# A change to a kernel

A Trainium2 kernel in Tile. Each change is traced through the code before it is run; then its result is given, and at the end why.

## The inputs

From the reference program:

~~~python
D_MODEL = 1024
BATCH = 1
SEQ = 1024
DEPTH = 1
PLE_DIM = 256
NORM_EPS = 1e-6
S5_WIDTH = 512
S5_GROUP = 16
S5_GROUPS = S5_WIDTH // S5_GROUP
S5_STATE = 64
S5_DT_MIN = 1e-3
S5_DT_MAX = 1e-1
LRU_WIDTH = 1280
LRU_HEADS = 10
LRU_HEAD_DIM = LRU_WIDTH // LRU_HEADS
LRU_C = 8.0
CONV_WIDTH = 4
IN_SPLITS = (
    S5_WIDTH,
    2 * S5_WIDTH,
    2 * S5_WIDTH + LRU_WIDTH,
    2 * S5_WIDTH + 2 * LRU_WIDTH,
    2 * S5_WIDTH + 2 * LRU_WIDTH + D_MODEL,
)
IN_COLS = 2 * S5_WIDTH + 2 * LRU_WIDTH + 2 * D_MODEL
kernel_name = 'hybrid_s5_rglru_gated_parallel'
~~~

The reference program's inputs, by name, type and shape:

~~~text
x: float32 [1, 1024, 1024]
p: float32 [1, 1, 1024, 256]
g_pre: float32 [1, 1024]
w_in: float32 [1, 1024, 5632]
s5_a_re: float32 [1, 32, 64]
s5_a_im: float32 [1, 32, 64]
s5_log_dt: float32 [1, 32]
s5_b_re: float32 [1, 32, 64, 16]
s5_b_im: float32 [1, 32, 64, 16]
s5_c_re: float32 [1, 32, 16, 64]
s5_c_im: float32 [1, 32, 16, 64]
s5_d: float32 [1, 512]
w_glu: float32 [1, 512, 1024]
w_bs: float32 [1, 512, 1024]
conv_w: float32 [1, 4, 1280]
conv_b: float32 [1, 1280]
lru_w_a: float32 [1, 10, 128, 128]
lru_b_a: float32 [1, 1280]
lru_w_x: float32 [1, 10, 128, 128]
lru_b_x: float32 [1, 1280]
lru_lambda: float32 [1, 1280]
w_bl: float32 [1, 1280, 1024]
w_out: float32 [1, 1024, 1024]
g_post: float32 [1, 1024]
w_ple: float32 [1, 256, 1024]
w_ple_gate: float32 [1, 1024, 1024]
~~~

## The kernel

This version passes the check below. Parts that the changes do not touch are left out, as marked.

~~~python
import math
from contextlib import ExitStack
import concourse.bass as bass
import concourse.tile as tile
from concourse import mybir
from concourse._compat import with_exitstack
from concourse.masks import make_identity
F32 = mybir.dt.float32
F32R = mybir.dt.float32r
I32 = mybir.dt.int32
AF = mybir.ActivationFunctionType
ALU = mybir.AluOpType
PSUM = bass.MemoryType.PSUM
DRAM = bass.MemoryType.DRAM
P = 128
NT = 1024
HT = 512
ND = 8
NS = 4
NL = 10
EPS = 1e-6
MAGIC = 12582912.0
# ... lines 23 to 25 left out
TWO_PI = (6.28125, 0.0019340515136718750, 1.2552365660667419e-06, -4.6957524e-10)
CPAR = (("g_pre", 8), ("g_post", 8), ("lam", 10), ("b_a", 10), ("b_x", 10), ("conv_b", 10), ("conv_w", 40))
SPAR = (("a_re", 48), ("a_im", 48), ("log_dt", 48), ("d_skip", 32), ("b", 1024), ("c", 1024))
F_ROWS = (0, 1, 4, 2, 5, 3, 6, 7)
PAIRS = (30, 32, 34)
def weight_plan():
    blocks, quads, light = [], [], set()
    def chunk(names):
        first = len(blocks)
        blocks.extend(names)
        return (first, len(names))
    def cut(c):
        for o in range(0, c[1], 4):
            quads.append(("plain", c, o, min(4, c[1] - o)))
    def col(name, m, ks):
        return [(name, k, m) for k in ks]
    def plain(names):
        for o in range(0, len(names), 8):
            cut(chunk(names[o:o + 8]))
# ... lines 45 to 61 left out
    def gated(m, head):
        c = chunk(col("w_in", m, range(ND)))
        quads.append(("plain", c, 0, 4))
        if head >= 0:
            plain([("w_a", head, 0), ("w_x", head, 0)])
        quads.append(("plain", c, 4, 4))
# ... lines 68 to 90 left out
    def outs(m, ks):
        cut(chunk(col("w_out", m, ks) + col("w_out", m + 2, ks)))
# ... lines 93 to 107 left out
BLOCKS, QUADS, LIGHT = weight_plan()
FIRST = ("O2",)
def chunk_users():
    last, begun = {}, {}
    for i, q in enumerate(QUADS):
        for c in q[1:2] if q[0] == "plain" else q[1:3]:
            if q[0] in FIRST or q[0] == "plain" and q[2] == 0:
                begun[c] = i
            last[begun[c], c] = i
    return last
LAST = chunk_users()
class Weights:
    RING = 6
    RAW = 4
    BY_DMA = ("w_bs", "w_out", "w_ple_gate")
    def __init__(self, ctx, tc, src):
        self.nc = tc.nc
        self.src = src
        self.rawp = ctx.enter_context(tc.tile_pool(name="wraw", bufs=self.RAW))
        self.tmp = ctx.enter_context(tc.tile_pool(name="wtmp", bufs=1))
        self.ring = ctx.enter_context(tc.tile_pool(name="wring", bufs=self.RING))
# ... lines 129 to 137 left out
    def load(self, c):
        if c[1] == 2:
            t = self.tmp.tile([P, 2 * P], F32, tag="rawg", name=f"wraw{self.loads}")
        else:
            t = self.rawp.tile([P, 8 * P], F32, tag="raw", name=f"wraw{self.loads}")
        self.loads += 1
        self.nc.sync.dma_start(t[:, :c[1] * P], self.src[:, c[0] * P:(c[0] + c[1]) * P])
        return t
    def fetch(self, upto):
        while self.fetched <= min(upto, len(QUADS) - 1):
            q = QUADS[self.fetched]
            need = 2 if q[0] in FIRST else 1 if q[0] == "plain" and q[2] == 0 else 0
            small = need == 1 and q[1][1] == 2
            live = self.live[small] = [i for i in self.live[small] if i >= len(self.done) - len(self.owed)]
            if need + len(live) > (1 if small else self.RAW):
                return
            for c in q[1:1 + need]:
                live.append(LAST[self.fetched, c])
                self.raws[c] = self.load(c)
            self.fetched += 1
    def sum(self, upto):
        G = self.nc.gpsimd
        while len(self.ready) <= min(upto, len(QUADS) - 1):
# ... lines 161 to 164 left out
            light = q[1] in LIGHT
            if q[0] == "O2" and len(self.done) < i:
                return
            def add(name, a, b, op, into=None):
                if into is None:
                    s[name] = self.tmp.tile([P, HT], F32, tag=name, name=f"w{name}_{i}")
                else:
                    s[name] = s[into]
                (self.nc.vector if light else G).tensor_tensor(s[name], s[a], s[b], op)
# ... lines 174 to 189 left out
    def make(self, upto):
        nc = self.nc
        while len(self.done) <= min(upto, len(QUADS) - 1):
# ... lines 193 to 195 left out
            t = self.ring.tile([P, 2, 4, P], F32R, tag="q", name=f"wq{i}")
# ... lines 197 to 199 left out
            q = QUADS[i]
            if q[0] in ("plain", "A22") and (q[1] in LIGHT or BLOCKS[q[1][0]][0] in self.BY_DMA
                                             and i < len(QUADS) - 2 * ND):
                nc.scalar.activation(lo, src, AF.Copy, scale=-1.0)
                nc.gpsimd.dma_start(lo.bitcast(F32), src, accum_op=ALU.add)
# ... lines 205 to 207 left out
    def lows(self, upto):
        while self.owed and self.owed[0][0] <= upto:
            _, lo, src, hi = self.owed.pop(0)
            self.nc.vector.tensor_tensor(lo, src, hi.bitcast(F32), ALU.subtract)
    def next(self):
        self.make(self.pos)
        self.lows(self.pos)
        t = self.done[self.pos]
        n = QUADS[self.pos][3]
        self.pos += 1
        return [(t[:, 0, b, :], t[:, 1, b, :]) for b in range(n)]
    def ahead(self, held=1):
        n = self.pos + self.RING - 1 - held
        self.make(n)
        self.lows(n - 1)
        self.fetch(n + 8)
        self.sum(n + 2)
# ... lines 225 to 235 left out
):
    nc = tc.nc
    V, S, G, T = nc.vector, nc.scalar, nc.gpsimd, nc.tensor
    const = ctx.enter_context(tc.tile_pool(name="const", bufs=1))
    dram = ctx.enter_context(tc.tile_pool(name="dram", bufs=1, space=DRAM))
    px = ctx.enter_context(tc.tile_pool(name="px", bufs=2, space=PSUM))
    wide_ctx = ExitStack()
    pw2 = wide_ctx.enter_context(tc.tile_pool(name="pw2", bufs=3, space=PSUM))
    W = Weights(ctx, tc, w)
    pages = ctx.enter_context(tc.tile_pool(name="pages", bufs=1))
    page_pool = {i: pages for i in range(14)}
    def page(i, name, dt=F32R):
        return page_pool[i].tile([P, 2 * NT], dt, tag=f"pg{i}", name=name)
    ple_d = dram.tile([ND, P, NT], F32, name="ple_d")
    sgl_d = dram.tile([ND, P, NT], F32, name="sgl_d")
    sgs_d = dram.tile([ND, P, NT], F32, name="sgs_d")
    sil_d = dram.tile([NS, P, NT], F32, name="sil_d")
    ms_d = dram.tile([ND, P, NT], F32, name="ms_d")
    u_d = dram.tile([NS, 8, 16, 8, P], F32, name="u_d")
    y_d = dram.tile([NS, 8, 8, 16, P], F32, name="y_d")
    pt_d = dram.tile([2, 8, 32 * P], F32, name="pt_d")
    h_d = dram.tile([ND, P, NT], F32, name="h_d")
    def cst(shape, name, value=None, dt=F32):
        t = const.tile(shape, dt, name=name)
        if value is not None:
            V.memset(t, value)
        return t
# ... lines 263 to 277 left out
    HALF = [slice(0, HT), slice(HT, NT)]
    def split(hi, lo, src, eng=None):
        S.activation(hi, src, AF.Copy)
        (eng or V).tensor_tensor(lo, src, hi.bitcast(F32), ALU.subtract)
    def three(ps, wb, xb, start, stop, more=False, xl_last=False):
        (wh, wl), (xh, xl) = wb, xb
        T.matmul(ps, wh, xh, start=start, stop=False, skip_group_check=more)
        for a, b in ((wl, xh), (wh, xl)) if xl_last else ((wh, xl), (wl, xh)):
            T.matmul(ps, a, b, start=False, stop=stop and a is (wh if xl_last else wl), skip_group_check=more)
    def wide(name):
        return pw2.tile([P, NT], F32, tag="pw2", name=name)
    def bank(name):
        return pp.tile([P, HT], F32, tag="pp", name=name)
    bg = []
    def tick():
        for g in list(bg):
            if next(g, bg) is bg:
                bg.remove(g)
    def drain():
        while bg:
            tick()
    def plain(nk, rhs, name, halves=(0, 1), wblocks=None):
# ... lines 300 to 311 left out
    def two(nk, rhs, name, pre=lambda k: None, ps=None):
# ... lines 313 to 327 left out
        return ps
    def rows(rhs, name, nk=ND, between=lambda q: False):
        ps = wide(f"ps_{name}")
        k, held = 0, 1
        while k < nk:
            W.ahead(held)
            for wb in W.next():
                for h in range(2):
                    three(ps[:, HALF[h]], wb, rhs(k, h), k == 0, k == nk - 1)
                k += 1
                if k % 2 == 0:
                    tick()
            held = 1 + bool(between(k // 4 - 1))
        return ps
    def tok_rstd(v, ssqs, n, name, res, diag):
        nch = n // P
        ps = px.tile([P, HT], F32, tag="px", name=f"pst_{name}")
# ... lines 345 to 361 left out
        for h in range(n // HT):
            pb = px.tile([P, HT], F32, tag="px", name=f"psb_{name}_{h}")
# ... lines 364 to 398 left out
    def weave(*gens):
        gens = list(gens)
        while gens:
            for g in list(gens):
                if next(g, weave) is weave:
                    gens.remove(g)
            yield
    def quarter(t):
        return t.rearrange("p (k n) -> p k n", n=HT)
    tc.swap_default_side()
    edge = ctx.enter_context(tc.tile_pool(name="edge", bufs=1))
    edge.tile([P, 120], F32, name="edge")
    s5x = ExitStack()
    sk = s5x.enter_context(tc.tile_pool(name="sk", bufs=1))
    pctx = ExitStack()
    prob = pctx.enter_context(tc.tile_pool(name="prob", bufs=1))
    pro = pctx.enter_context(tc.tile_pool(name="pro", bufs=1))
    x_half = [pool.tile([P, 4, NT], F32, name=f"xt{i}") for i, pool in enumerate((pro, prob))]
    def xt(k, s=slice(0, NT)):
        return x_half[k // 4][:, k % 4, s]
    def two_rows(i, name, dt=F32):
        return page(i, name, dt).rearrange("p (k n) -> p k n", k=2)
# ... lines 421 to 426 left out
    NPAR = sum(n for _, n in SPAR)
    NPT = NPAR - 2048
    pt = scratch[:, :NPT]
    braw = page(7, "braw", F32)
    ET = mybir.EngineType
    ctx.enter_context(tc.manual_schedule(engines={ET.PE, ET.DVE, ET.Activation, ET.Pool}))
    sgn = sk.tile([P, 1], F32, name="sgn")
    bb = sk.tile([P, 512], F32, name="bb")
    d_skip = sk.tile([16, 32], F32, name="d_skip")
    r8 = sk.tile([P, 16], F32, name="r8")
    sinp = sk.tile([P, 160], F32, name="sinp")
    cosp = sk.tile([P, 160], F32, name="cosp")
    pw = sk.tile([P, 2, 9, 32], F32, name="pw")
    toep = sk.tile([P, 4, P], F32, name="toep")
    tq = sk.tile([P, 4, 32], F32, name="tq")
# ... lines 442 to 444 left out
    warm = px.tile([P, HT], F32, tag="px", name="warm")
    for _ in range(8):
        T.matmul(warm[:, :P], ones, ones, start=True, stop=True)
    def load_x(ks):
        for k in ks:
            nc.sync.dma_start(xt(k), x[k * P:(k + 1) * P, :])
# ... lines 451 to 463 left out
    def weights(upto):
        W.make(upto)
        W.lows(upto)
# ... lines 467 to 474 left out
    def g32(t):
        return t.rearrange("p (g c) -> p g c", g=32)
    pw_r, pw_i = pw[:, 0], pw[:, 1]
    bb_1 = g32(bb)
    def s5_params():
        used = [NPT]
        def take(n):
            used[0] += n
            assert used[0] <= 2 * NT
            return scratch[:, used[0] - n:used[0]]
# ... lines 485 to 492 left out
        ex1, _ = yield from pexp(take, ex_in, 58)
# ... lines 494 to 498 left out
            V.tensor_scalar(z, el, 2.0, None, ALU.add)
            yield
            V.reciprocal(z, z)
            yield
            V.tensor_tensor(z, z, el, ALU.mult)
            yield
            V.tensor_tensor(z2, z, z, ALU.mult)
            yield
            V.tensor_scalar(lg, z2, 1.0 / 19.0, None, ALU.mult)
            for n in (17, 15, 13, 11, 9, 7, 5, 3):
                yield
                V.scalar_tensor_tensor(lg, lg, 1.0 / n, z2, ALU.add, ALU.mult)
            yield
            V.scalar_tensor_tensor(lg, lg, 1.0, z, ALU.add, ALU.mult)
            V.tensor_scalar(z2, cp["lam"], -1.0, 0.0, ALU.mult, ALU.max)
            yield
            V.scalar_tensor_tensor(lg, lg, 2.0, z2, ALU.mult, ALU.add)
            yield
            V.tensor_scalar(sp8, lg, 8.0, None, ALU.mult)
            V.tensor_scalar(nsp8, lg, -8.0, None, ALU.mult)
        ex2 = []
        def magnitude():
            mg_in = take(48)
            V.tensor_tensor(mg_in, pv["a_re"], dt, ALU.mult)
            yield
            V.tensor_scalar(mg_in[:, 32:48], mg_in[:, 32:48], 8.0, None, ALU.mult)
            yield
            ex2.extend((yield from pexp(take, mg_in, 48)))
        yield from weave(softplus(), magnitude())
        mag, em1 = (t[:, 0:32] for t in ex2)
        V.tensor_copy(r8, ex2[0][:, 32:48])
        yield "exp"
        yield
        ph = take(160)
        V.tensor_tensor(ph[:, 0:48], pv["a_im"], dt, ALU.mult)
        for m in range(7):
            V.tensor_scalar(ph[:, 16 * m + 48:16 * m + 64], ph[:, 32:48], 8.0 * 2 ** m, None, ALU.mult)
        yield
        kq, sn, cs, cosm = (take(160) for _ in range(4))
        V.tensor_scalar(kq, ph, 1.0 / (2.0 * math.pi), MAGIC, ALU.mult, ALU.add)
        V.tensor_scalar(kq, kq, MAGIC, None, ALU.subtract)
        for c in TWO_PI:
            V.scalar_tensor_tensor(ph, kq, -c, ph, ALU.mult, ALU.add)
        V.tensor_scalar(ph, ph, 3.1415925, -3.1415925, ALU.min, ALU.max)
        S.activation(sn, ph, AF.Sin, scale=0.5)
        S.activation(cs, ph, AF.Sin, scale=-0.5, bias=halfpi)
        yield
        V.scalar_tensor_tensor(sinp, sn, 2.0, cs, ALU.mult, ALU.mult)
        V.scalar_tensor_tensor(cosm, sn, -2.0, sn, ALU.mult, ALU.mult)
        V.tensor_scalar(cosp, cosm, 1.0, None, ALU.add)
        yield "trig"
        G.memset(pw_r[:, 0, :], 1.0)
        G.memset(pw_i[:, 0, :], 0.0)
        G.tensor_tensor(pw_r[:, 1, :], mag, cosp[:, 0:32], ALU.mult)
        G.tensor_tensor(pw_i[:, 1, :], mag, sinp[:, 0:32], ALU.mult)
        for n in (1, 2, 4):
            yield
            br = pw_r[:, n:n + 1, :].to_broadcast([P, n, 32])
            bi = pw_i[:, n:n + 1, :].to_broadcast([P, n, 32])
            ar, ai = pw_r[:, 1:1 + n, :], pw_i[:, 1:1 + n, :]
            dr, di = pw_r[:, 1 + n:1 + 2 * n, :], pw_i[:, 1 + n:1 + 2 * n, :]
            t = tq[:, :n, :]
            G.tensor_tensor(t, ai, bi, ALU.mult)
            G.tensor_tensor(dr, ar, br, ALU.mult)
            G.tensor_tensor(dr, dr, t, ALU.subtract)
            G.tensor_tensor(t, ai, br, ALU.mult)
            G.tensor_tensor(di, ar, bi, ALU.mult)
            G.tensor_tensor(di, di, t, ALU.add)
        yield
        nr, den, zr, zi, tz = (take(32) for _ in range(5))
        lr, li = pv["a_re"][:, :32], pv["a_im"][:, :32]
        ni = pw_i[:, 1, :]
        G.tensor_tensor(nr, mag, cosm[:, 0:32], ALU.mult)
        G.tensor_tensor(nr, nr, em1, ALU.add)
        G.tensor_tensor(den, lr, lr, ALU.mult)
        G.tensor_tensor(tz, li, li, ALU.mult)
        G.tensor_tensor(den, den, tz, ALU.add)
        yield "den"
        V.reciprocal(den, den)
        yield
        G.tensor_tensor(zr, nr, lr, ALU.mult)
        G.tensor_tensor(tz, ni, li, ALU.mult)
        G.tensor_tensor(zr, zr, tz, ALU.add)
        G.tensor_tensor(zr, zr, den, ALU.mult)
        yield
        G.tensor_tensor(zi, ni, lr, ALU.mult)
        G.tensor_tensor(tz, nr, li, ALU.mult)
        G.tensor_tensor(zi, zi, tz, ALU.subtract)
        G.tensor_tensor(zi, zi, den, ALU.mult)
        def wide(t, sign):
            if sign:
                s_ = take(32)
                G.tensor_tensor(s_, t, sgn.to_broadcast([P, 32]), ALU.mult)
                t = s_
            return t.unsqueeze(2).to_broadcast([P, 32, 16])
        yield
        pzt = page(3, "pzt", F32)
        pz, pt_ = (pzt[:, 512 * i:512 * i + 512].rearrange("p (r j g) -> p r j g", r=2, j=8) for i in range(2))
        z_r, z_i = (t.unsqueeze(1).to_broadcast([P, 8, 32]) for t in (zr, zi))
        rv, iv = (t[:, 7::-1, :] for t in (pw_r, pw_i))
        def powers_zoh():
            V.tensor_tensor(pz[:, 0], rv, z_r, ALU.mult)
            V.tensor_tensor(pt_[:, 0], iv, z_i, ALU.mult)
            V.tensor_tensor(pz[:, 0], pz[:, 0], pt_[:, 0], ALU.subtract)
            V.tensor_tensor(pz[:, 1], rv, z_i, ALU.mult)
            V.tensor_tensor(pt_[:, 1], iv, z_r, ALU.mult)
            V.tensor_tensor(pz[:, 1], pz[:, 1], pt_[:, 1], ALU.add)
            V.tensor_tensor(pz[:, 1], pz[:, 1], sgn.unsqueeze(2).to_broadcast([P, 8, 32]), ALU.mult)
        turned.extend((powers_zoh, pzt))
        yield
        b1, b2, bt = (g32(braw[:, 512 * j:512 * j + 512]) for j in range(3))
        zrb, zis = wide(zr, False), wide(zi, True)
        G.tensor_tensor(bb_1, b1, zrb, ALU.mult)
        G.tensor_tensor(bt, b2, zis, ALU.mult)
        G.tensor_tensor(bb_1, bb_1, bt, ALU.subtract)
    turned = []
    def turn():
        pzt = turned[1]
        ps = px.tile([P, HT], F32, tag="px", name="pwT")
        for n in range(4):
            T.transpose(ps[:, n * P:(n + 1) * P], pzt[:, n * P:(n + 1) * P], ident)
        pzs = pzt[:, 1024:1536]
        S.activation(pzs, ps, AF.Copy)
        nc.sync.dma_start(pt_d.rearrange("r (h q) (g n) -> (q g) (r h) n", h=2, n=P),
                          pzs.rearrange("p (m n) -> p m n", n=P))
    cosv = cosp[:, 32:].rearrange("p (m i) -> p m i", m=8)
    sinv = sinp[:, 32:].rearrange("p (m i) -> p m i", m=8)
    e_tab = {}
    def s5_ladders():
        t = page(6, "etab", F32)
        e1 = t[:, :512].rearrange("p (r i n) -> p r i n", r=2, i=16)
        e2 = t[:, 512:768].rearrange("p (r i n) -> p r i n", r=2, i=16)
        tm = t[:, 768:1024].rearrange("p (r i n) -> p r i n", r=2, i=16)
        e_tab[1], e_tab[2] = e1, e2
        for e, m0, steps in ((e1, 1, 4), (e2, 5, 3)):
            V.memset(e[:, 0, :, 0:1], 1.0)
            V.memset(e[:, 1, :, 0:1], 0.0)
            for m in range(steps):
                n = 1 << m
                er, ei = (v[:, m0 + m, :].unsqueeze(1).unsqueeze(3).to_broadcast([P, 2, 16, n]) for v in (cosv, sinv))
                src, dst, t_ = e[:, :, :, 0:n], e[:, :, :, n:2 * n], tm[:, :, :, :n]
                V.tensor_tensor(dst, src, er, ALU.mult)
                V.tensor_tensor(t_, src, ei, ALU.mult)
                V.tensor_tensor(dst[:, 0], dst[:, 0], t_[:, 1], ALU.subtract)
                V.tensor_tensor(dst[:, 1], dst[:, 1], t_[:, 0], ALU.add)
                if m % 2:
                    yield
    prep = s5_params()
    def prep_all(n):
        for i, at in enumerate(prep):
            if at == "trig":
                bg.append(s5_ladders())
            if i % n == n - 1:
                yield
    adds = []
    def square(k):
        sq = sqs[k % 2][:, k // 2 % 2] if k else ssq
        if k in (1, 3):
            (V if k == 1 else G).tensor_tensor(sq, xt(k), xt(k), ALU.mult)
        else:
            S.activation(sq, xt(k), AF.Square)
        if k:
            adds.append(sq)
    def add_squares(left):
        while len(adds) > left:
            V.tensor_tensor(ssq, ssq, adds.pop(0), ALU.add)
    rb = []
    ssqs = [ssq]
    stats = tok_rstd(pro.tile([P, 4 * ND], F32, name="rs_pre"), ssqs, NT, "pre", rb, sdp[:, 1])
    hq = {}
    def hplain(k, h):
        hi, lo = hq[f"B{1 + k // 4}{1 + h}"]
        return hi[:, k % 4, :], lo[:, k % 4, :]
    def h_hi(k):
        for h in range(2):
            xs = xt(k, HALF[h])
            V.scalar_tensor_tensor(xs, xs, gpre[:, k:k + 1], rb[h], ALU.mult, ALU.mult)
            S.activation(hplain(k, h)[0], xs, AF.Copy)
    def h_lo(k):
        for h in range(2):
            hi, lo = hplain(k, h)
            (G if h and k else V).tensor_tensor(lo, xt(k, HALF[h]), hi.bitcast(F32), ALU.subtract)
        nc.sync.dma_start(h_d[k], xt(k))
    def h_pages(names):
        for n, i0 in names:
            hq[n] = [quarter(page(i0 + j, f"h{n}{j}")) for j in range(2)]
    rows_ps = []
    def evict(m):
        sb = ple_sb[m // 2][:, m % 2]
        S.activation(sb, rows_ps[m], AF.Copy)
        nc.sync.dma_start(ple_d[m], sb)
    A, E, Q = square, evict, weights
    plan = {0: ((A, 0), (A, 1)),
            1: ((Q, 1), (E, 0), (A, 2), (A, 3)),
            2: ((A, 4), (Q, 2), (E, 1), (A, 5)),
            3: ((A, 6), (E, 2), (A, 7)),
            4: ((Q, 3), (E, 3)),
            5: ((E, 4), (Q, 4)),
            6: ((E, 5), (Q, 5), (Q, 6)),
            7: ()}
    for m in range(ND):
        if m % 2 == 0:
            wb = W.next()
        ps = wide(f"ps_ple{m}")
        rows_ps.append(ps)
        for k in range(2):
            for h in range(2):
                three(ps[:, HALF[h]], wb[2 * (m % 2) + k], (p_hi[:, k, HALF[h]], p_lo[:, k, HALF[h]]), k == 0, k == 1,
                      xl_last=m == 0)
            if k == 0 and m == 7:
                next(stats)
        if m == 5:
            next(stats)
            next(stats)
        for f, a in plan[m]:
            f(a)
            if f is square:
                add_squares(1)
        if m == 3:
            add_squares(0)
        W.fetch(9)
    h_pages((("B11", 0), ("B12", 10)))
    h_hi(0)
    evict(6)
    h_lo(0)
    evict(7)
    h_hi(1)
    nc.sync.dma_start(braw[:, :1024], spar[:, NPT:NPT + 1024])
    S.activation(d_skip, pt[:16, NPT - 32:], AF.Copy)
    def u_half(m, h, ps, up):
        up = up.rearrange("p (j k) -> p j k", j=8)
        S.activation(up.rearrange("p j k -> p k j"), ps.rearrange("p (k j) -> p k j", j=8), AF.Copy)
        nc.sync.dma_start(u_d[m].rearrange("g c j k -> (g c) j k")[:, :, 64 * h:64 * h + 64], up)
    ups = quarter(page(9, "ups", F32))
    us = [wide(f"ps_u{t}") for t in range(3)]
    wbs = [W.next() for _ in range(3)]
    def u_col(t, k, wb):
        for h in range(2):
            three(us[t][:, HALF[h]], wb[k % 4], hplain(k, h), k == 0, k == ND - 1)
    for k in range(4):
        if k == 2:
            h_pages((("B21", 4), ("B22", 12)))
        if k:
            h_hi(k + 1)
            h_lo(k)
            W.make(6 + k)
            W.lows(5 + k)
        for t in range(3):
            u_col(t, k, wbs[t])
    for k in (4, 5, 6):
        h_hi(k + 1)
        h_lo(k)
    W.lows(9)
    h_lo(7)
    bg.append(prep_all(7))
    for t in range(3):
        wb = W.next()
        for k in range(4, ND):
            u_col(t, k, wb)
            if k % 2:
                W.ahead()
                tick()
        for h in range(2):
            up = ups[:, 2 * t + h, :] if t < 2 else pro.tile([P, HT], F32, tag=f"up{h}", name=f"up{h}")
            u_half(t, h, us[t][:, HALF[h]], up)
    pctx.close()
    ev = s5x.enter_context(tc.tile_pool(name="ev", bufs=2))
    wk = s5x.enter_context(tc.tile_pool(name="wk", bufs=1))
    cc = wk.tile([P, 2, 512], F32, tag="cc", name="cc")
    nc.sync.dma_start(cc, spar[:, NPT + 1024:].rearrange("p (r n) -> p r n", r=2))
    c_1, c_2 = (g32(cc[:, i]) for i in range(2))
    s5 = {}
    def s5_table(hb):
        tt = wk.tile([P, 2, 2, P], F32, tag="tt", name=f"tt{hb}", bufs=2)
        s5["tt", hb] = tt
        sb = wk.tile([P, 2, 2, P], F32, tag="sb", name=f"sb{hb}")
        for i in range(2):
            e1 = e_tab[1][:, :, 2 * hb + i].unsqueeze(2).to_broadcast([P, 2, 8, 16])
            e2 = e_tab[2][:, :, 2 * hb + i]
            for r, t in ((0, tt), (1, sb)):
                V.tensor_tensor(t[:, :, i].rearrange("p r (a b) -> p r a b", b=16),
                                e2[:, r].unsqueeze(1).unsqueeze(3).to_broadcast([P, 2, 8, 16]), e1, ALU.mult)
            yield
        V.tensor_tensor(tt[:, 0], tt[:, 0], sb[:, 1], ALU.subtract)
        V.tensor_tensor(tt[:, 1], tt[:, 1], sb[:, 0], ALU.add)
        yield
    wload = {}
    def s5_load(hb):
        if hb > 7:
            return
        t = page(2 + hb % 2, f"wn{hb}", F32).rearrange("p (s r n) -> p s r n", s=2, r=2)
        for r in range(2):
            nc.sync.dma_start(t[:, 0, r],
                              pt_d[r, :, HT * hb:HT * hb + HT].unsqueeze(0).to_broadcast([16, 8, HT]))
        nc.sync.dma_start(
            t[:, 1].rearrange("p r n -> p (r n)"),
            sbt[:, NT * hb:NT * hb + NT].unsqueeze(1).to_broadcast([16, 8, NT]))
        U = wk.tile([P, 4, P], F32, tag="U", name=f"U{hb}", bufs=2)
        nc.sync.dma_start(U, u_d[hb // 2][4 * (hb % 2):4 * (hb % 2) + 4].rearrange("g c j k -> (c j) g k"))
        wload[hb] = t, U
    def powers(t, hb, sl):
        return t[:, sl, 4 * hb:4 * hb + 4].rearrange("p d g -> p g d").unsqueeze(3)
    def s5_out_weights(hb):
        if hb == 0:
            G.tensor_tensor(cc[:, 0], cc[:, 0], sgn.to_broadcast([P, 512]), ALU.mult)
        ca = wk.tile([P, 4, 9, 16], F32, tag="ca", name=f"ca{hb}", bufs=2)
        s5["ca", hb] = ca
        t9 = wk.tile([P, 576], F32, tag="kt", name=f"t9_{hb}").rearrange("p (g d c) -> p g d c", g=4, d=9)
        pr, pi = (powers(t, hb, slice(0, 9)).to_broadcast([P, 4, 9, 16]) for t in (pw_r, pw_i))
        c1, c2 = (t[:, 4 * hb:4 * hb + 4, :].unsqueeze(2).to_broadcast([P, 4, 9, 16]) for t in (c_1, c_2))
        G.tensor_tensor(ca, pr, c1, ALU.mult)
        G.tensor_tensor(t9, pi, c2, ALU.mult)
        G.tensor_tensor(ca, ca, t9, ALU.subtract)
    def s5_main(hb, table, before):
        b, i0, g0 = hb // 2, 2 * hb, 4 * (hb % 2)
        ta = wk.tile([P, 2, 2, P], F32, tag="ta", name=f"ta{hb}")
        tb = wk.tile([P, 2, 2, P], F32, tag="tb", name=f"tb{hb}")
        tt = s5["tt", hb]
        ca = s5["ca", hb]
        wn, U = wload.pop(hb)
        V.tensor_tensor(wn[:, 0], wn[:, 0], wn[:, 1], ALU.mult)
        win = wn[:, 0, 0].rearrange("p (g n) -> p g n", g=4)
        V.tensor_tensor(wn[:, 0, 0], wn[:, 0, 0], wn[:, 0, 1], ALU.subtract)
        dd = wk.tile([16, 4, 16], F32, tag="dd", name=f"dd{hb}")
        G.tensor_tensor(
            dd, ident[:16, :16].unsqueeze(1).to_broadcast([16, 4, 16]),
            d_skip[:, 4 * hb:4 * hb + 4].unsqueeze(2).to_broadcast([16, 4, 16]), ALU.mult)
        yield
        before()
        s5_load(hb + 1)
        if hb == 7:
            h_load(2, "T2", "B22")
        kt = wk.tile([P, 576], F32, tag="kt", name=f"kt{hb}")[:16, :HT].rearrange("p (g m) -> p g m", g=4)
        ps = px.tile([P, HT], F32, tag="px", name=f"pkt{hb}")
        for g in range(4):
            T.matmul(ps[32 * g:32 * g + 16, :P], bb_1[:, 4 * hb + g, :],
                     ca[:, g, 0:8, :].rearrange("p d c -> p (d c)"), start=True, stop=True, tile_position=(0, 32 * g))
        pin = px.tile([P, 2, 2, P], F32, tag="px", name=f"pin{hb}")
        for g in range(4):
            T.matmul(pin[:, g // 2, g % 2, :], win[:, g, :], U[:, g, :], start=True, stop=True)
        for g in range(4):
            S.activation(kt[:, g, :], ps[32 * g:32 * g + 16, :P], AF.Copy)
        V.tensor_tensor(kt[:, :, 0:16], kt[:, :, 0:16], dd, ALU.add)
        for j in range(8):
            nc.sync.dma_start(toep[j::8, :, 16 * j:P], kt[:, :, 0:P - 16 * j])
        if hb == 7:
            h_load(6, "T4", "B21")
        next(table, None)
        yield
        pq = wk.tile([P, 4, P], F32, tag="pq", name=f"pq{hb}").rearrange("p (r i) n -> p r i n", r=2)
        for g2 in range(2):
            for r in range(2):
                S.activation(pq[64 * g2:64 * g2 + 64, r], pin[64 * r:64 * r + 64, :, g2, :], AF.Copy)
        q = wk.tile([P, 2, 2, P], F32, tag="q", name=f"q{hb}")
        cosb = tt[:, 0].unsqueeze(1).to_broadcast([P, 2, 2, P])
        sinb = tt[:, 1].unsqueeze(1).to_broadcast([P, 2, 2, P])
        V.tensor_tensor(ta, pq, cosb, ALU.mult)
        V.tensor_tensor(tb, pq, sinb, ALU.mult)
        V.tensor_tensor(q[:, 0], ta[:, 0], tb[:, 1], ALU.add)
        V.tensor_tensor(q[:, 1], ta[:, 1], tb[:, 0], ALU.subtract)
        if hb < 7:
            s5_out_weights(hb + 1)
        yield
        for r in range(2):
            for i in range(2):
                V.tensor_tensor_scan(q[:, r, i], r8[:, i0 + i:i0 + i + 1].to_broadcast([P, P]), q[:, r, i], 0.0,
                                     ALU.mult, ALU.add)
        next(table, None)
        e = P - 1
        V.tensor_tensor(ta, q, cosb, ALU.mult)
        V.tensor_tensor(tb, q, sinb, ALU.mult)
        yield
        V.memset(q[:, :, :, 0:1], 0.0)
        for g2 in range(2):
            s = slice(64 * g2, 64 * g2 + 64)
            V.tensor_tensor(q[:64, :, g2, 1:], ta[s, 0, :, :e], tb[s, 1, :, :e], ALU.subtract)
            V.tensor_tensor(q[64:, :, g2, 1:], ta[s, 1, :, :e], tb[s, 0, :, :e], ALU.add)
        next(table, None)
        yield
        def finish():
            for _ in table:
                pass
            ysb = wk.tile([P, 4, P], F32, tag="ysb", name=f"ysb{hb}")
            ps = px.tile([P, HT], F32, tag="px", name=f"py{hb}")
            for g in range(4):
                o_ = ps[:, g * P:(g + 1) * P]
                T.matmul(o_, toep[:, g, :], U[:, g, :], start=True, stop=False)
                T.matmul(o_, ca[:, g, 1:9, :].rearrange("p d c -> p (d c)"), q[:, g // 2, g % 2, :],
                         start=False, stop=True)
            S.activation(ysb.rearrange("p g k -> p (g k)"), ps, AF.Gelu_apprx_tanh)
            for g in range(4):
                nc.sync.dma_start(y_d[b][:, g0 + g], ysb[:, g])
        return finish
    def s5_all():
        for _ in prep:
            yield
        turned[0]()
        yield
        yield
        turn()
        yield
        s5_load(0)
        h_load(7, "T1", "B12")
        yield from s5_table(0)
        h_load(8, "T3", "B11")
        yield
        s5_out_weights(0)
        before = lambda: None
        for hb in range(8):
            if hb == 6:
                bg.append(t_early())
            before = yield from s5_main(hb, s5_table(hb + 1) if hb < 7 else iter(()), before)
        yield
        before()
    def light(wm, dst, silu, tile, **kw):
        ps = rows(hplain, f"L{wm}", **kw)
        t = tile(f"sg_{wm}")
        S.activation(t, ps, AF.Sigmoid)
        if silu:
            V.tensor_tensor(t, t, ps, ALU.mult)
        if dst is not None:
            nc.sync.dma_start(dst, t)
        return t
    def ev_tile(name):
        return ev.tile([P, NT], F32, tag="c", name=name)
    u3 = rows(hplain, "u3")
    def u_last():
        up = ev_tile("up3")
        for h in range(2):
            u_half(3, h, u3[:, HALF[h]], up[:, HALF[h]])
        yield
    lf = {}
    lop = {"T2": [3, 14], "T1": [9, 16], "T3": [17, 2], "T4": [7, 8]}
    def lpage(n, i):
        lop[n][i] = quarter(page(lop[n][i], f"l{n}{i}"))
    def t_low(n):
        for k in range(4):
            V.tensor_tensor(lop[n][1][:, k, :], lf[n][:, k], lop[n][0][:, k, :].bitcast(F32), ALU.subtract)
    def t_high(n):
        lpage(n, 0)
        for k in range(4):
            S.activation(lop[n][0][:, k, :], lf[n][:, k], AF.Copy)
    def t_subs(n, a, b):
        for k in range(4):
            V.tensor_tensor(lf[n][:, k], lf[a][:, k], lf[b][:, k], ALU.subtract)
            if k % 2:
                yield
    def t_early():
        yield from t_subs("T1", "T1", "T3")
        while "T2" not in lf:
            yield
        yield
        yield
        yield from t_subs("T2", "T2", "T1")
        t_high("T2")
        t_high("T1")
    def h_load(i, t, n):
        lf[t] = quarter(page(i, f"f{t}", F32))
        for k in range(4):
            nc.sync.dma_start(lf[t][:, k], h_d[4 * (n[1] == "2") + k][:, HALF[n[2] == "2"]])
    bg.append(u_last())
    bg.append(s5_all())
    for m in range(2):
        light(4 + m, sil_d[m], True, ev_tile)
    for m in range(ND):
        light(36 + m, sgl_d[m], False, ev_tile)
    for m in range(PAIRS[0] - 28):
        light(28 + m, sgs_d[m], False, ev_tile)
    drain()
    s5x.close()
    gctx = ExitStack()
    gp = gctx.enter_context(tc.tile_pool(name="gp", bufs=1))
    page_pool.update({i: gp for i in (14, 15, 16, 17)})
    def t_build():
        lpage("T2", 1)
        t_low("T2")
        yield
        lpage("T1", 1)
        t_low("T1")
        yield
        yield from t_subs("T3", "T2", "T3")
        t_high("T3")
        yield from t_subs("T4", "T4", "T2")
        lpage("T3", 1)
        lpage("T4", 0)
        for k in range(4):
            S.activation(lop["T4"][0][:, k, :], lf["T4"][:, k], AF.Copy)
        t_low("T3")
        yield
        lpage("T4", 1)
        t_low("T4")
    def lprod(ps, op, start):
        W.ahead()
        for k, wb in enumerate(W.next()):
            three(ps, wb, (op[0][:, k, :], op[1][:, k, :]), start and k == 0, k == 3, not start)
    def gate_out(m, h, t, src):
        S.activation(t, src, AF.Sigmoid)
        nc.sync.dma_start(sgs_d[m - 28][:, HALF[h]], t)
    wide_ctx.close()
    gps = gctx.enter_context(tc.tile_pool(name="gps", bufs=1, space=PSUM))
    def gbank(i, name):
        return gps.tile([P, HT], F32, tag=f"gb{i}", name=name)
    bg.append(t_build())
    lu = quarter(page(15, "lu", F32))
    xs = [gbank(p_, f"lX{p_}") for p_ in range(3)]
    for p_ in range(3):
        tick()
        lprod(xs[p_], hq["B11"], True)
        S.activation(lu[:, p_], xs[p_], AF.Copy)
        tick()
    for p_, m in enumerate(PAIRS):
        o = gp.tile([P, NT], F32, tag="c", name=f"lo{p_}", bufs=2)[:, HALF[0]]
        lprod(xs[p_], hq["B21"], False)
        gate_out(m, 0, o, xs[p_])
        tick()
        tick()
    for p_, m in enumerate(PAIRS):
        z, w_ = (gbank((4, 0, 2)[p_] + i, f"l{'ZW'[i]}{p_}") for i in range(2))
        c = gp.tile([P, NT], F32, tag="c", name=f"lc{p_}", bufs=2)
        gb, o = (c[:, HALF[i]] for i in range(2))
        u = lu[:, p_]
        lprod(z, lop["T2"], True)
        V.tensor_tensor(z, z, u, ALU.add)
        S.activation(u, z, AF.Copy)
        tick()
        lprod(w_, lop["T1"], True)
        S.activation(gb, w_, AF.Copy)
        V.tensor_tensor(w_, w_, u, ALU.add)
        tick()
        lprod(z, lop["T3"], False)
        V.tensor_tensor(gb, gb, z, ALU.add)
        gate_out(m + 1, 1, gb, gb)
        tick()
        lprod(w_, hq["B22"], False)
        gate_out(m, 1, u, w_)
        lprod(z, lop["T4"], False)
        gate_out(m + 1, 0, o, z)
    drain()
    gctx.close()
    pw2 = wide_ctx.enter_context(tc.tile_pool(name="pw2", bufs=3, space=PSUM))
    lctx = ExitStack()
    l1 = lctx.enter_context(tc.tile_pool(name="l1", bufs=1))
    yl, yl_raw = {}, {}
    yr = []
    def yrow(k):
        if k % 2 == 0:
            yr.append(page(6 + k // 2, f"yr{k // 2}", F32).rearrange("p (k n) -> p k n", k=2))
        return yr[k // 2][:, k % 2]
    bops = {}
    def bop(name, i, j):
        bops[name] = [quarter(page(n, f"b{name}{n}")) for n in (i, j)]
    bop("B11", 2, 3)
    def bq(q, k):
        return yr[(k + 4 * (q // 20)) // 2][:, k % 2, HALF[q % 10 - 1]]
    def bsplit(name, k, src):
        hi, lo = bops[name]
        split(hi[:, k, :], lo[:, k, :], src)
    def lru_head(m):
        w_ = [conv_w[:, 4 * m + j:4 * m + j + 1] for j in range(4)]
        c = l1.tile([P, NT], F32, tag="c", name=f"c{m}", bufs=2)
        g = l1.tile([P, NT], F32, tag="g", name=f"g{m}", bufs=2)
        r, i, ta, sq = (l1.tile([P, NT], F32, tag=n, name=f"{n}{m}") for n in ("r", "i", "ta", "sq"))
        chl = l1.tile([P, 2, NT], F32R, tag="chl", name=f"chl{m}")
        def conv(ps):
            S.activation(c, ps, AF.Identity, scale=w_[3], bias=conv_b[:, m:m + 1])
            for d in (1, 2, 3):
                V.scalar_tensor_tensor(c[:, d:], ps[:, :NT - d], w_[3 - d], c[:, d:], ALU.mult, ALU.add)
        def early():
            yield
            for h in range(2):
                split(chl[:, 0, HALF[h]], chl[:, 1, HALF[h]], c[:, HALF[h]])
        def gate(ps):
            S.activation(sq, ps, AF.Sigmoid)
            V.tensor_tensor(g, sq, ps, ALU.mult)
        held = []
        def gates(h):
            if h == 0:
                held.extend(W.next())
            for t, b, bias in ((r, held[0], b_a), (i, held[1], b_x)):
                ps = px.tile([P, HT], F32, tag="px", name=f"pg{m}{h}")
                three(ps, b, (chl[:, 0, HALF[h]], chl[:, 1, HALF[h]]), True, True)
                S.activation(t[:, HALF[h]], ps, AF.Sigmoid, bias=bias[:, m:m + 1])
            if h == 1:
                bg.append(late())
            return h == 0
        def late():
            S.activation(ta, r, AF.Tanh, scale=sp8[:, m:m + 1])
            V.tensor_tensor(i, i, c, ALU.mult)
            S.activation(r, r, AF.Exp, scale=nsp8[:, m:m + 1])
            S.activation(sq, r, AF.Square)
            yield
            V.scalar_tensor_tensor(ta, sq, 1.0, ta, ALU.add, ALU.mult)
            S.activation(ta, ta, AF.Sqrt)
            yield
            V.tensor_tensor(i, i, ta, ALU.mult)
            V.tensor_tensor_scan(sq, r, i, 0.0, ALU.mult, ALU.add)
            yield
            t = yrow(m) if m < 8 else l1.tile([P, NT], F32, tag=f"yr{m}", name=f"yr{m}")
            V.tensor_tensor(t, sq, g, ALU.mult)
            yl_raw[m] = t
            yield
            if m < 4:
                bsplit("B11", m, bq(11, m))
                yield
                V.tensor_tensor(bq(11, m), bq(12, m), bq(11, m), ALU.subtract)
            elif m < 8:
                V.tensor_tensor(bq(12, m - 4), bq(22, m - 4), bq(12, m - 4), ALU.subtract)
        return conv, early, gate, gates
    between = lambda q: False
    for m in range(NL):
        conv, early, gate, gates = lru_head(m)
        conv(rows(hplain, f"rx{m}", between=between))
        bg.append(early())
        gate(rows(hplain, f"rg{m}"))
        between = gates
    gel = []
    def gel_load():
        for i in range(2):
            gel.append(page(10 + i, f"gel{i}", F32).rearrange("p (b n) -> p b n", b=2))
        for b in range(NS):
            nc.sync.dma_start(gel[b // 2][:, b % 2].rearrange("p (j k) -> p j k", j=8),
                              y_d[b].rearrange("j g c k -> (g c) j k"))
    light(6, sil_d[2], True, lambda name: l1.tile([P, NT], F32, tag="c", name=name, bufs=2), between=between)
    sil3 = light(7, None, True, lambda name: l1.tile([P, 2, NT], F32R, tag="chl", name=name).bitcast(F32)[:, 0])
# ... lines 1123 to 1130 left out
    pp = ctx.enter_context(tc.tile_pool(name="pp", bufs=6, space=PSUM))
    rp = ctx.enter_context(tc.tile_pool(name="rp", bufs=1))
    page_pool.update({i: rp for i in (14, 15, 16, 17, 18)})
    h2 = ctx.enter_context(tc.tile_pool(name="h2", bufs=1))
    geo = []
    def gel_build():
        for _ in range(3):
            yield
        for b in range(NS):
            t = page(12 + b, f"geo{b}").rearrange("p (s n) -> p s n", s=2)
            geo.append(t)
            S.activation(t[:, 0], gel[b // 2][:, b % 2], AF.Copy)
            yield
            V.tensor_tensor(t[:, 1], gel[b // 2][:, b % 2], t[:, 0].bitcast(F32), ALU.subtract)
            yield
    def bprod(ps, name, start):
        W.ahead()
        hi, lo = bops[name]
        for k, wb in enumerate(W.next()):
            three(ps, wb, (hi[:, k, :], lo[:, k, :]), start and k == 0, k == 3, not start)
    def btail(ps, wb, h, start):
        for k, w_ in zip((8, 9), wb):
            three(ps, w_, (yl[k][:, 0, HALF[h]], yl[k][:, 1, HALF[h]]), start and k == 8, k == 9, not start)
    def brow(d, h, gt, ps):
        V.tensor_tensor(gt, gt, ps, ALU.mult)
        nc.sync.dma_start(ms_d[d][:, HALF[h]], gt)
    def b21_ops():
        bop("B21", 0, 1)
        for k in range(4):
            bsplit("B21", k, bq(21, k))
            if k % 2:
                yield
    bg.append(b21_ops())
    bg.append(gel_build())
    bu = quarter(page(18, "bu", F32))
    xs = [px.tile([P, HT], F32, tag="px", name=f"bX{p}") if p < 2 else bank(f"bX{p}") for p in range(4)]
    gts = []
    for p_ in range(4):
# ... lines 1169 to 1171 left out
        if p_ < 2:
            gts.append(h2.tile([P, NT], F32, tag=f"g{p_}", name=f"bg{p_}"))
# ... lines 1174 to 1188 left out
    def t_ops():
        for k in range(4):
            t = btmp[:, k % 2, :]
            V.tensor_tensor(t, bq(22, k), bq(11, k), ALU.subtract)
            bsplit("T2", k, t)
            yield
            V.tensor_tensor(bq(21, k), bq(21, k), t, ALU.subtract)
            yield
        for k in range(4):
            bsplit("T1", k, bq(11, k))
            yield
    ysf = [page(10 + i, f"ysf{i}", F32).rearrange("p (k n) -> p k n", k=2) for i in range(2)]
    def ysr(j):
        return ysf[j // 2][:, j % 2]
# ... lines 1203 to 1205 left out
    btmp = quarter(page(1, "btmp", F32))
    bg.append(t_ops())
    def ger(k, h):
        return geo[k][:, 0, HALF[h]], geo[k][:, 1, HALF[h]]
    def brows(rhs, name, nk):
        ps = [bank(f"ps_{name}{h}") for h in range(2)]
        for k in range(nk):
            if k % 4 == 0:
                W.ahead()
                wb = W.next()
            for h in range(2):
                three(ps[h], wb[k % 4], rhs(k, h), k == 0, k == nk - 1)
            if k % 2:
                tick()
        return ps
    def by_slot(t, h):
        return t.rearrange("p (k j) -> p j k", j=8)[:, 4 * h:4 * h + 4]
    def slots(ps):
        return ps.rearrange("p (j k) -> p j k", j=4)
# ... lines 1225 to 1233 left out
    def late_ops():
        for name, i, j, q in (("T3", 12, 13, 12), ("B22", 14, 15, 22), ("T4", 0, 1, 21)):
            bop(name, i, j)
            for k in range(4):
                bsplit(name, k, bq(q, k))
            yield
        yield
        for j in range(NS):
            ys.append(page(PG[(16, 17, 18, 0)[j]], f"ys{j}").rearrange("p (s n) -> p s n", s=2))
            for h in range(2):
                split(ys[j][:, 0, HALF[h]], ys[j][:, 1, HALF[h]], ysr(j)[:, HALF[h]])
                yield
    PG = (9, 18, 11, 2, 3, 16, 17, 4, 5, 12, 13, 10, 14, 15, 0, 1, 6, 7, 8)
    late_bl = late_ops()
    next(late_bl)
    bg.append(late_bl)
    gls = []
    gsp = []
    def sgs_load():
        n = len(gls)
        if n < ND:
            g = gsp[n // 2 % 2][:, n % 2]
            nc.sync.dma_start(g, sgs_d[F_ROWS[n]])
            gls.append(g)
    def bmul(ps, name, held=1):
        W.ahead(held)
        hi, lo = bops[name]
        for k, b in enumerate(W.next()):
            three(ps, b, (hi[:, k, :], lo[:, k, :]), False, k == 3, True)
    for p_ in range(4):
        m, u = 2 * p_, bu[:, p_, :]
        ga = h2.tile([P, NT], F32, tag="g0", name=f"ga{p_}")
        gb = h2.tile([P, NT], F32, tag="g1", name=f"gb{p_}")
# ... lines 1267 to 1299 left out
    def quads8(idx, name):
        t = [[quarter(page(idx[2 * s + q], f"{name}{s}{q}")) for q in range(2)] for s in range(2)]
        return lambda s, k: t[s][k // 4][:, k % 4, :]
    mgt = []
    def mgrow(d):
        return mgt[d // 2][:, d % 2]
    def mg(q, k):
        return mgrow(k + 4 * (q // 20))[:, HALF[q % 10 - 1]]
    mop = {}
    def op(name, i):
        mop[name] = [quarter(page(PG[i + s], f"m{name}{s}")) for s in range(2)]
    def lagged(lo, src, hi):
        S.activation(hi, src, AF.Copy)
        late.append((lo, src, hi))
        flush(1)
    def flush(n=0):
        while len(late) > n:
            lo, src, hi = late.pop(0)
            V.tensor_tensor(lo, src, hi.bitcast(F32), ALU.subtract)
    def op_split(name, k, src):
        lagged(mop[name][1][:, k, :], src, mop[name][0][:, k, :])
# ... lines 1321 to 1327 left out
    def t_raw(k):
        q11, q12, q22, t = mg(11, k), mg(12, k), mg(22, k), tmp[:, k % 2, :]
        V.tensor_tensor(q11, q12, q11, ALU.subtract)
        V.tensor_tensor(t, q22, q11, ALU.subtract)
        op_split("T2", k, t)
        V.tensor_tensor(q12, q22, q12, ALU.subtract)
        op_split("T3", k, q12)
        V.tensor_tensor(mg(21, k), mg(21, k), t, ALU.subtract)
        flush()
    def ysr_(k, h):
        return ys[k][:, 0, HALF[h]], ys[k][:, 1, HALF[h]]
    def ms_load(n):
        if n < ND:
            msr[n] = h2.tile([P, NT], F32, tag=f"g{n % 2}", name=f"msr{n}")
            nc.sync.dma_start(msr[n], ms_d[F_ROWS[n]])
    def t_row(k):
        yield
        t_raw(k)
    def b11_row(k):
        for _ in range(4):
            yield
        op_split("B11", k, mg(11, k))
        flush()
    for n, d in enumerate(F_ROWS):
# ... lines 1352 to 1361 left out
        if n < 2:
            G.dma_start(mgrow(d), ms_d[d], accum_op=ALU.add)
            bg.append(b11_row(d))
        ms_load(n + 2)
        if 3 < d < 7:
            bg.append(t_row(d % 4))
    x1p = []
    def x1(k, h):
        return x1p[k // 2][:, k % 2, HALF[h]]
    def t1_ops():
        op("T1", 16)
        for k in range(4):
            if k == 3:
                yield
                yield
            op_split("T1", k, mg(11, k))
            if k:
                flush()
                yield
    def b22_ops():
        op("B22", 7)
        for k in range(4):
            op_split("B22", k, mg(22, k))
            if k % 2:
                flush()
                yield
    def last_op():
        op("T4", 12)
        for k in range(4):
            op_split("T4", k, mg(21, k))
            if k % 2:
                yield
        flush()
        for i in (3, 4, 5, 6):
            x1p.append(page(PG[i], f"x1{i}", F32).rearrange("p (k n) -> p k n", k=2))
        for k in range(ND):
            nc.sync.dma_start(x1p[k // 2][:, k % 2], x[k * P:(k + 1) * P, :])
    mix = {1: [None] * 2, 0: [None] * 2}
    sq, ssq = ([t[:, HALF[i]] for i in range(2)] for t in (
        h2.tile([P, NT], F32, tag=f"g{j}", name=n) for j, n in enumerate(("sq", "ssq"))))
    counts, pending = [0, 0], [[], []]
    def mixt(row, h):
        if mix[h][row // 4] is None:
            mix[h][row // 4] = quarter(page(PG[((0, 2), (18, 11))[h][row // 4]], f"mix{h}{row // 4}", F32))
        return mix[h][row // 4][:, row % 4, :]
    def square(h, src):
        n = counts[h]
        counts[h] += 1
        if n == 0:
            S.activation(ssq[h], src, AF.Square)
        else:
            add_square(h)
            S.activation(sq[n % 2], src, AF.Square)
            pending[h].append(sq[n % 2])
    def add_square(h):
        for t in pending[h]:
            V.tensor_tensor(ssq[h], ssq[h], t, ALU.add)
        pending[h].clear()
    def product(ps, name, start, then=lambda: None):
        W.ahead()
        hi, lo = mop[name]
        for k, wb in enumerate(W.next()):
            three(ps, wb, (hi[:, k, :], lo[:, k, :]), start and k == 0, k == 3, not start)
        then()
        tick()
    def first_ops():
        t_raw(3)
        yield
        yield from t1_ops()
    bg.append(first_ops())
    xs = [bank(f"oX{p}") for p in range(4)]
    for p_ in range(4):
        def keep():
            S.activation(mixt(2 * p_, 1), xs[p_], AF.Copy)
            if p_ > 1:
                S.activation(mixt(2 * p_, 0), xs[p_], AF.Copy)
        product(xs[p_], "B11", True, keep)
    bg.append(b22_ops())
    for p_ in range(2):
        product(xs[p_], "B21", False)
# ... lines 1442 to 1444 left out
    for p_ in range(4):
# ... lines 1446 to 1449 left out
        if p_ == 3:
            bg.append(last_op())
        ps = bank(f"oZ{p_}")
        product(ps, "T3", True)
# ... lines 1454 to 1478 left out
        for _ in st:
# ... lines 1480 to 1491 left out
        def rhs(k, _):
            return hl(0, k), hl(1, k)
# ... lines 1494 to 1507 left out
            def finish(ps, cs):
                S.activation(sb[:, cs], ps, AF.Sigmoid)
                V.tensor_tensor(sb[:, cs], sb[:, cs], pl[:, cs], ALU.mult)
                V.tensor_tensor(sb[:, cs], sb[:, cs], x1(m, h)[:, cs], ALU.add)
                nc.sync.dma_start(out[m * P:(m + 1) * P, h * HT + cs.start:h * HT + cs.stop], sb[:, cs])
# ... lines 1513 to 1532 left out
    dg = quarter(page(PG[1], "diags", F32))
    bg.append(post_half(1))
    for name, row in (("T4", 1), ("T4", 3), ("T4", 5), ("T4", 7), ("B21", 4), ("B21", 6)):
        c, ps = mixt(row, 0), bank(f"oV{row}")
# ... lines 1537 to 1540 left out
    drain()
    bg.append(post_half(0))
    gate_half(1, x1hl[1])
    drain()
    gate_half(0, x1hl[0])
def kernel(**inputs):
# ... lines 1547 to 1550 left out
    def cols(v):
        return v.reshape(-1, P).T
# ... lines 1553 to 1558 left out
    def states(v):
        return np.concatenate([np.tile(v.T, (2, 1)), v.reshape(16, P).T], axis=1)
    def stacked(re, im):
        def rows(t):
            return t.transpose(1, 0, 2).reshape(64, 512)
        return np.concatenate([np.concatenate([rows(t) for t in (re, im)]),
                               np.concatenate([rows(t) for t in (im, re)])], axis=1)
    v = {
        "g_pre": cols(a["g_pre"][0]),
# ... lines 1568 to 1576 left out
        "d_skip": np.tile(a["s5_d"][0].reshape(32, 16).T, (8, 1)),
# ... lines 1578 to 1593 left out
    aps = [
        nc.dram_tensor(n, t.shape, mybir.dt.from_np(t.dtype), kind="ExternalInput").ap()
        for n, t in arrays.items()
    ]
    aps.append(nc.dram_tensor("out_t", (NT, NT), F32, kind="ExternalOutput").ap())
# ... lines 1599 to 1603 left out
~~~

## The check

Each version is built for the chip and then run in the instruction-level simulator with its race detector on. The run must end, and the outputs must be finite and agree with the reference within bounds. A version can fail by a data race, a semaphore race, a deadlock, NaN or inf, wrong values, a read of memory that it has not written, or a refusal by the build. The simulator fills memory that was never written with NaN and refuses most reads of bytes that still belong to an earlier tile. Tile gives a tile its slot at its first write; tiles of one tag take their slots in the order in which the code first writes them, while other ready work may be reordered; a deadlock over slots is found when the kernel is built. The race detector takes semaphore waits and drains, with what follows from them, as order. Queue order serves between TensorE's matmuls and transposes, except in the row-tile case below; on another engine it does not order a compute instruction's write after an earlier compute instruction's read, whatever the distance. It also counts as data races, when nothing orders them, two engines on one PSUM bank and 32-partition quadrant, reads included; two matmuls from different row tiles of one tiling mode into one bank and quadrant; and two Pool instructions in which different Q7 cores both read or both write the same 16 partitions, the cores being counted from each operand's start partition. A wait on an engine's compute instruction covers its earlier compute instructions. Most reads of SBUF or PSUM bytes last written under another tensor's name are refused, padding included.

## Change 1, to the kernel above

~~~diff
--- before.py
+++ after.py
@@ -641,7 +641,7 @@
                 V.tensor_tensor(t_, src, ei, ALU.mult)
                 V.tensor_tensor(dst[:, 0], dst[:, 0], t_[:, 1], ALU.subtract)
                 V.tensor_tensor(dst[:, 1], dst[:, 1], t_[:, 0], ALU.add)
-                if m % 2:
+                if m % 2 and m0 == 1:
                     yield
     prep = s5_params()
     def prep_all(n):
@@ -890,7 +890,9 @@
                 nc.sync.dma_start(y_d[b][:, g0 + g], ysb[:, g])
         return finish
     def s5_all():
-        for _ in prep:
+        for at in prep:
+            if at == "trig":
+                bg.append(s5_ladders())
             yield
         turned[0]()
         yield
@@ -907,6 +909,8 @@
         for hb in range(8):
             if hb == 6:
                 bg.append(t_early())
+            if hb in (1, 3, 5):
+                yield
             before = yield from s5_main(hb, s5_table(hb + 1) if hb < 7 else iter(()), before)
         yield
         before()
@@ -921,7 +925,6 @@
         return t
     def ev_tile(name):
         return ev.tile([P, NT], F32, tag="c", name=name)
-    u3 = rows(hplain, "u3")
     def u_last():
         up = ev_tile("up3")
         for h in range(2):
@@ -956,8 +959,9 @@
         lf[t] = quarter(page(i, f"f{t}", F32))
         for k in range(4):
             nc.sync.dma_start(lf[t][:, k], h_d[4 * (n[1] == "2") + k][:, HALF[n[2] == "2"]])
-    bg.append(u_last())
     bg.append(s5_all())
+    u3 = rows(hplain, "u3")
+    bg.insert(0, u_last())
     for m in range(2):
         light(4 + m, sil_d[m], True, ev_tile)
     for m in range(ND):
~~~

### Trace

1. The hunks, in the diff's order.
   - `s5_ladders`: it yields only while `m0 == 1`. It touches page 6 (`etab`) and `e_tab`.
   - `s5_all`, first loop: it now reads `at` and appends `s5_ladders()` on "trig".
   - `s5_all`, hb loop: one extra `yield` before hb 1, 3 and 5.
   - `u3 = rows(hplain, "u3")` is removed from its old place (tag `pw2`).
   - `bg.append(s5_all())` now precedes `u3`, and `bg.insert(0, u_last())` follows it.

2. Ladder trips. For e1, steps=4 yields at m=1 and m=3. For e2, steps=3 has no yield. The generator needs three ticks where it needed four. The arithmetic and the slices (n=1,2,4,8 and 1,2,4) are the same, so all 16 and 8 entries are still filled.

3. Two consumers of one generator: can `prep_all` and `s5_all` collide on `prep`? `tick` calls `next(g, bg)` for one generator at a time, and both are suspended outside `prep` when they yield. Each item goes to exactly one of them. Both test for "trig", so the ladder is appended once whichever receives it. Losing "trig" to `s5_all` is the hazard that the new test covers.

4. Is the ladder complete before `s5_table(0)` reads `e_tab`? Tile derives dependencies from code order, so this must hold in emission. After "trig", `s5_params` yields three times in the loop, then once, then "den", then four more: nine items. `prep_all(7)` takes seven per tick and `s5_all` one.
   - Fastest case: "trig" is the first of a batch in tick T. `prep_all` takes six more and `s5_all` one, leaving two.
   - T+1: `prep_all` takes two and ends. `s5_all` finds `prep` empty, runs `turned[0]()` and yields.
   - T+2: the second bare yield.
   - T+3: `turn()`, then yield.
   - T+4: `s5_load(0)`, `h_load(7, "T1", "B12")`, and the first part of `s5_table(0)`.
   - `list(bg)` is a copy, so the ladder first runs in T+1, after `s5_all` in the list, then in T+2 and T+3, where it ends.

   The table reads in T+4, one tick later. Four ladder ticks would have ended behind the table's first reads in T+4; the first hunk removes that. If `s5_all` itself draws "trig", `prep` empties in T+2 and the table comes in T+5, which is looser.

5. Names at run time. `s5_all` now runs inside `u3`'s four ticks. `h_load`, `t_early`, `lf`, `lop` and `turn` are all defined above the new `bg.append`. `u3` itself is read only by `u_last`, created after it.

6. Pages taken during `u3`. Its operands are `hplain` pages 0, 1, 10, 11, 4, 5, 12 and 13. The early S5 part writes pages 2 or 3 (`wn`, `pzt`), 6, 7 and 8. These sets are disjoint. `h_load(7, "T1", "B12")` replaces `braw` only after `prep` is exhausted, whose tail holds the last `braw` reads; `powers_zoh` reads `zr` and `zi` before either load. The line naming scratch's page is left out, but its printed readers all precede these loads.

7. PSUM. `u3` takes a `pw2` slot from `us[0]`, whose last readers, the `u_half` copies, are already written. `turn` uses `px`, another bank, so PE transposes amid `u3`'s groups clear no `has_written` bits of `u3`: the Trainium skill confines that clearing to the output's bank and quadrants. Later wides are `L4`, `L5`, `L36`; the third needs `u3`'s slot. `u_last`, first in `bg`, reads `u3` in `L4`'s first tick.

8. Does an S5 load now overtake `u_d[3]`? `s5_load(6)` is the first to read it, in `s5_main(5)`. Only four ticks fall before `u_last` is queued, and hb 0 alone takes several steps. `u_d[0]` was written by `u_half(0, ...)` before `u3`. The `ev` tag "c" keeps its order: `up3`, then `sg_4`.

9. The extra yields. They fall before `s5_main(hb)` starts, with `before` pending. Between them no other generator writes `ca`, `U`, `toep`, `q`, `tt` or `px`. For hb=5, `finish` of hb 4 still runs before `s5_load(6)` takes hb 4's U slot. Page 3: `wn7`'s last read is in the step that calls `h_load(2, ...)`, and `t_high("T2")` follows two yields and `t_subs`. A slot cycle therefore does not form.

10. Weighing. The riskiest new access is `s5_table(0)` reading `e_tab`, one tick behind the ladder's end in the tightest case; `if m % 2 and m0 == 1:` closes it. No printed line leaves an unordered pair, an unwritten read or a slot cycle. The forecast is that the version passes.

Verdict before the run: it passes the check (chance of passing: 92 in 100).

### Result

The version passed the check.

## Why change 1 passed

A near version read memory that it had not written, or went out of bounds:

~~~text
RuntimeError: Attempt to read data for sbuf tensor etab_809 (id: 77) accessed memory that's potentially conflicting with
  - p_lo_118 (line 248, id: 17)
~~~

From that version to this one:

~~~diff
--- before.py
+++ after.py
@@ -642,5 +642,5 @@
                 V.tensor_tensor(dst[:, 0], dst[:, 0], t_[:, 1], ALU.subtract)
                 V.tensor_tensor(dst[:, 1], dst[:, 1], t_[:, 0], ALU.add)
-                if m % 2:
+                if m % 2 and m0 == 1:
                     yield
     prep = s5_params()
@@ -891,5 +891,7 @@
         return finish
     def s5_all():
-        for _ in prep:
+        for at in prep:
+            if at == "trig":
+                bg.append(s5_ladders())
             yield
         turned[0]()
@@ -908,4 +910,6 @@
             if hb == 6:
                 bg.append(t_early())
+            if hb in (1, 3, 5):
+                yield
             before = yield from s5_main(hb, s5_table(hb + 1) if hb < 7 else iter(()), before)
         yield
~~~

The tightest place is `s5_table(0)`, which reads `e_tab` while `s5_ladders` may still be unfinished. Moving `bg.append(s5_all())` ahead of `u3` lets `s5_all` consume `prep` beside `prep_all(7)`. If `prep_all` draws "trig" in tick T, nine items follow. In the tight case `turned[0]()` runs in T+1, `turn()` in T+3, and the first table reads come in T+4. The ladder, appended after `s5_all`, first runs in T+1. With `if m % 2 and m0 == 1:` it needs three ticks and ends in T+3.

The near version keeps `if m % 2:`, so the ladder needs four ticks. Its last trip, e2 with m=2, which writes columns 4 to 7, comes in T+4 behind the table's reads. The message fits: a read of `etab` meets bytes that still belong to `p_lo`. Those columns are likely the bytes. It also shows that `e_tab` was filled in, so `prep_all` drew "trig" there.

In the kernel before the change, `s5_all` was appended only after `u3`'s four ticks. The deciding rule, a refused read of bytes left by an earlier tensor, comes from the message. Tile takes dependencies from traced order, so a read written before its writer is not made to wait for it.

On a chip. No chip run of this version is shown, and a pass in the simulator leaves that open.

The trace in hindsight. Step 4 decided it: it placed the ladder's end in T+3 and the table's reads in T+4, and said that four ladder ticks would end behind those reads. The near run shows that outcome. Recounted: nine items after "trig", four ticks in `u3`, three ladder ticks against four, and the third later wide tile taking `u3`'s slot all hold. Step 6 leaned on the unprinted page of `scratch`, and the position of "trig" in its batch depends on left-out lines of `s5_params`, which step 4 met by taking the fastest case. The pass settles the doubts about the `u_d[3]` load and the slot cycle for the checker. The trace named no second fault.

To carry over. When a generator that reads a table is queued earlier in a cooperative loop, count ticks from the table's trigger to its last write and to the first read, including the order of the two within one tick.
